# A change to a kernel

A Trainium2 kernel in raw Bass. Each change is traced through the code before it is run; then its result is given, and at the end why.

## The inputs

From the reference program:

~~~python
D_MODEL = 2048
BATCH = 1
SEQ = 512
DEPTH = 1
D_MIX = D_MODEL
SSM_WIDTH = D_MIX // 2
SSM_GROUP = 16
SSM_GROUPS = SSM_WIDTH // SSM_GROUP
SSM_STATE = 64
SSM_CHUNK = 128
DIFF_WIDTH = D_MIX // 4
DIFF_HEADS = 4
DIFF_HEAD_DIM = DIFF_WIDTH // (2 * DIFF_HEADS)
DIFF_V_DIM = 2 * DIFF_HEAD_DIM
XATTN_WIDTH = D_MIX - SSM_WIDTH - DIFF_WIDTH
XATTN_HEADS = 4
XATTN_HEAD_DIM = XATTN_WIDTH // XATTN_HEADS
MEM_TOKENS = 256
ROPE_THETA = 10000.0
Q_BLOCK = 128
NORM_EPS = 1e-6
MASK_VALUE = -1e30
_first_inputs = first_inputs
_narrow_inputs = first_inputs
CHUNK = 64
MIX_WIDTH = D_MODEL
CONV_WIDTH = MIX_WIDTH // 2
CONV_GROUPS = 16
CONV_K = 3
GLA_WIDTH = MIX_WIDTH - CONV_WIDTH
GLA_HEADS = 4
GLA_DK = GLA_WIDTH // 2
GLA_HEAD_K = GLA_DK // GLA_HEADS
GLA_HEAD_V = GLA_WIDTH // GLA_HEADS
GLA_RANK = 16
GLA_TAU = 16.0
EPS = 1e-6
SPLIT_SIZES = (CONV_WIDTH, CONV_WIDTH, CONV_WIDTH, CONV_WIDTH,
               GLA_DK, GLA_DK, GLA_WIDTH, GLA_WIDTH, GLA_RANK)
N_KV = 4
def setup_inputs(seed=0):
    out = dict(first_inputs(seed))
    for name, value in second_inputs(seed + 1).items():
        if name != "x":
            out[name + "_2"] = value
    for name, value in third_inputs(seed + 2).items():
        if name != "x":
            out[name + "_3"] = value
    return out
def setup_inputs(seed=0):
    import zlib
    import numpy as np
    out = dict(_drawn_inputs(seed))
    spreads = {}
    factors = {'norm_g_2': 8.0,
     'conv_b_2': 8.0,
     'gla_w_up_2': 8.0,
     'gla_b_gate_2': 64.0,
     'gla_norm_g_2': 49.886}
    for name, (base, spread) in spreads.items():
        noise = np.random.default_rng([zlib.crc32(name.encode()), seed]).standard_normal(out[name].shape)
        drawn = base * np.exp(spread * noise) if base else spread * noise
        out[name] = __import__('jax').numpy.asarray(drawn.astype(out[name].dtype))
    for name, factor in factors.items():
        out[name] = (out[name] * factor).astype(out[name].dtype)
    return out
~~~

## The kernel

This version passes the check below. Parts that the changes do not touch are left out, as marked.

~~~python
import concourse.bass as bass
from concourse import mybir
from contextlib import ExitStack
import math
F32 = mybir.dt.float32
F32R = mybir.dt.float32r
I32 = mybir.dt.int32
ALU = mybir.AluOpType
ACT = mybir.ActivationFunctionType
AX = mybir.AxisListType
P = 128
SEQ = 512
# ... lines 13 to 35 left out
        self.eng, self.sem, self.n = eng, sem, 0
# ... lines 37 to 58 left out
        before = self.freed[b]
# ... lines 60 to 64 left out
        b, _, before, _ = self.at[stage, key]
# ... lines 66 to 75 left out
        b, _, _, after = self.at[stage, key]
        return self.free[b], after
    def half_released(self, stage, key=0):
        b, _, _, after = self.at[stage, key]
# ... lines 80 to 99 left out
    return out
S_G, S_H, S_N = 64, 16, 64
S_W = S_G * S_H
S_L = P // S_H
S_B = SEQ // S_L
S_CG = P // S_H
S_C = S_G // S_CG
DF_H, DF_D, DF_V = 4, 64, 128
XA_H, XA_D, MEM = 4, 128, 256
LAMBDA_INIT = 0.8 - 0.6 * math.exp(-0.3 * 0)
MAGIC = 1.5 * 2.0 ** 23
TWO_PI = (6.28125, 1.93500518798828125e-3, 3.01991598196e-7)
PI_DOWN = 3.1415925
def block1(K):
    nc, T, ps, bk = K.nc, K.T, K.ps, K.bk
    hT, yT, X = K.A_kt, K.B_kt, K.X
    Bf, Xf = K.B, X.rearrange("p t d -> p (t d)")
    h_hi, h_lo = K.A_parts.rearrange("p (k t) -> p k t", t=SEQ), K.X_parts.rearrange("p t (k c) -> p t k c", c=P)
    mem_rows = Bf[:, 0:2 * D].rearrange("p (t d) -> p t d", d=D)
    memT = Bf[:, 2 * D:4 * D].rearrange("p (k m) -> p k m", m=MEM)
    norm_pre, norm_mem, b_glu = K.keep(KT), K.keep(KT), K.keep(8)
    subln, nlam, lamp = K.keep(1), K.keep(1), K.keep(2)
    invf = K.keep(1)
    d_skip = K.keep(S_G // 4)
    sgn = K.keep(2)
    mem_rstd = K.keep(MEM // P)
    mx, sums, rs = K.keep(2, 2), K.keep(4, 2), K.keep(2, 2)
    oss = K.keep(TT)
    a = K.arena()
    mk, mv = a("mk", XA_H, MEM), a("mv", MEM // P, XA_H * XA_D)
    setup_at = a.at[0]
    qr, kr = a("q", 2, SEQ), a("k", 2, SEQ)
    e = a("e", 2, 2, SEQ)
    pT = a("pT", 2, SEQ)
    obuf = a("o", TT, P)
    raw_at = a.at[0]
    raw = a("raw", 2, SEQ)
    v = a("v", 2, TT, DF_V)
    us = K.arena(raw_at)("us", 4, SEQ)
    ropeC, ropeS = a("cos", SEQ), a("sin", SEQ)
    tri, perm = a("tri", SEQ), a("perm", P)
    rope_at = a.at[0]
    rope_t = a("rope_t", 2, SEQ)
    u2_at = a.at[0]
    U2f, ybuf = a("U2", 2, S_CG * S_B), a("ybuf", 2, SEQ)
    vst_at = a.at[0]
    vst = a("vst", 2, S_B, S_G // 2)
    vt = K.reset
    s_ = K.arena(setup_at)
    pb_re, pb_im = s_("pb_re", S_G, S_L), s_("pb_im", S_G, S_L)
    pc_re, pc_im = s_("pc_re", S_G, S_L + 1), s_("pc_im", S_G, S_L + 1)
    z_re, z_im = s_("z_re", S_G), s_("z_im", S_G)
    inm = s_("inm", S_CG, P)
    krows, no_taps = s_("krows", 2, 2, P), s_("no_taps", 4, P)
    four_of = [slice(32 * a_, 32 * a_ + S_H) for a_ in range(4)]
    craw = s_("craw", 2, 3 * S_N)
    lam = s_("lam", 3, 8, S_G // 2)
    assert s_.at[0] <= raw_at
    braw = K.arena(u2_at)("braw", 4, S_CG * S_H)
    t = K.arena(0, Bf)
# ... lines 160 to 166 stand in the diff
    C2 = [t(f"C2{i}", 2, S_CG // 2, P) for i in range(2)]
    U2 = [U2f[:, i, :] for i in range(2)]
    ych = K.work[:, vst_at:vst_at + S_C * SEQ].rearrange("p (c s) -> p c s", s=SEQ)
    ych_hi, ych_lo = (K.work_parts[:, i * S_C * SEQ:(i + 1) * S_C * SEQ].rearrange("p (c s) -> p c s", s=SEQ) for i in range(2))
    sig = rope_t
    w = K.arena(vst_at)
    sq_act, sq_vec = w("sq_act", D), w("sq_vec", D)
    diag = K.arena(u2_at + 2 * SEQ)("diag", TT, P)
    half = K.arena(u2_at + 3 * SEQ)("half", SEQ)
    pos_i = K.arena(u2_at + SEQ)("pos_i", SEQ).bitcast(I32)
    w = K.arena(rope_at)
    ang, kk_ = w("ang", SEQ), w("turns", SEQ)
    w = K.arena(rope_at)
    scan_1, scan_2 = w("scan_1", 2, 8, S_G // 2), w("scan_2", 2, 8, S_G // 2)
    w = K.arena()
    araw = w("araw", 2, 2 * S_N)
    logdt = w("logdt", S_G)
    lqk = w("lqk", 4, DF_D)
    lqk_j = w("lqk_j", DF_D)
    tm = [w(f"tm{i}", S_G) for i in range(14)]
    pw_t = w("pw_t", 4 * S_G)
    w = K.arena()
    mix, gain_post, junk = w("mix", TT, D), w("gain_post", D), w("junk", 4, NC)
    U_d = nc.dram_tensor("u_blocks", (P, S_G, S_B), F32).ap()
    KD = nc.dram_tensor("taps", (S_H, S_G, 2 * P), F32).ap()
    CA_d = nc.dram_tensor("out_matrices", (S_C, P, S_CG * P), F32).ap()
    Y_d = nc.dram_tensor("y_channels", (S_G, S_H, S_L, S_B), F32).ap()
    col, c0 = {}, 0
    for n, wd in (("us", S_W), ("gs", S_W), ("qd", 512), ("kd", 512), ("vd", 512), ("gd", 512), ("qx", 512), ("gx", 512)):
        col[n] = c0
        c0 += wd
    W, WM, WG = T["w_in"][0], T["w_mem_kv"][0], T["w_glu"][0]
    def tile(name, i):
        st = ("tile", 1, name, i)
        if name == "mk":
            K.tile(st, [(WM, i * P, P)], "T", P, memT, MEM)
        elif name == "mv":
            K.tile(st, [(WM, 512 + i * P, P)], "N", P, memT, MEM)
        elif name == "glu":
            K.tile(st, [(WG, i * P, P)], "T", P, ych_hi, SEQ, kt=8, lo=ych_lo)
        else:
            K.tile(st, [(W, col[name] + i * P, P)], "T", P, h_hi, SEQ, lo=h_lo)
        return st
    ut = [tile("us", i) for i in range(S_C)]
    K.paired_tiles[1] = ut[0:2]
    script = [("x_rstd", 0), ("x_turn", 0), ("x_sq", 2), ("x_rstd", 1), ("x_turn", 1), ("x_rstd", 2), ("x_parts", 0), ("x_turn", 2),
              ("x_rstd", 3), ("x_parts", 1), ("split", ut[0], 0), ("split", ut[0], 1), ("pair", ut[0], 0), ("x_turn", 3),
              ("b1_tables", 0), ("x_parts", 2), ("split", ut[1], 0), ("split", ut[1], 1), ("pair", ut[1], 0), ("x_parts", 3),
              ("ss_0", 0), ("pair", ut[0], 1), ("pair", ut[1], 1)]
    mt = [t_ for h in range(XA_H) for t_ in (tile("mk", h), tile("mv", h))]
    K.tiles[mt[0]]["after"] += [(("m_turn", tt), k4) for tt in range(2) for k4 in range(KT // 4)]
    gates = [tile("gd", h) for h in range(DF_H)] + [tile("gx", h) for h in range(XA_H)]
    qt = [[tile(n, h) for n in ("qd", "kd", "vd")] for h in range(DF_H)]
    xt = [tile("qx", h) for h in range(XA_H)]
    gs = [tile("gs", i) for i in range(8)]
    glu = [tile("glu", i) for i in range(8)]
    script += [ut[0], ("ss_1", 0), ut[1], ("ss_2", 0), ("m_rstd", 0), ("m_rstd", 1), ut[2], ("m_turn", 0), ("ss_3", 0), ut[3],
               ("m_turn", 1), ut[4], ("powers", 0)]
    rounds = [[("sp_c", c - 2)] * (0 <= c - 2) + [("sp_b", c - 1)] * (0 <= c - 1 < S_C) + [("sp_a", c)] * (c < S_C)
              + [("sp_k", c - 1)] * (0 <= c - 1 < S_C)
              for c in range(S_C + 2)]
# ... lines 228 to 238 left out
    K.mids[qt[0][1]], K.mids[qt[0][2]] = [("rope", 0, 0)], [("rope", 0, 1)]
# ... lines 240 to 261 left out
    p2 = [("sp_d", c) for c in range(S_C)]
# ... lines 263 to 265 left out
        K.mids[tq] = [("vturn", h)] + attention_steps(n)
        script += [tq] + attention_steps(n + 1)
        K.mids[tk] = [("rope", h + 1, 0), p2.pop(0)]
        script += [tk] + attention_steps(n + 2)
        K.mids[tv] = [("rope", h + 1, 1), p2.pop(0)]
        script += [tv] + attention_steps(n + 3)
        n += 4
    K.mids[xt[0]] = [("vturn", DF_H - 1)] + attention_steps(n)
    script += [xt[0], p2.pop(0)] + attention_steps(n + 1)
    K.mids[xt[1]] = attention_steps(n + 2)
    script += [xt[1], p2.pop(0)] + attention_steps(n + 3)
    n += 4
    assert not p2 and units[n][0] == "x"
    script.append(("y_back", 0))
    for t_ in gs[0:2] + [xt[2]] + gs[2:4] + [xt[3]] + gs[4:8]:
        K.mids[t_] = attention_steps(n) if n < len(units) + 3 else []
        script.append(t_)
        if n + 1 < len(units) + 3:
            script += attention_steps(n + 1)
        n += 2
        if t_ == gs[2]:
            script.append(("gelu", 0))
    assert n >= len(units) + 3
    K.mids[gs[7]] = K.mids[gs[7]] + [("ych_parts", 0)]
    K.wo_order[1] = [4, 5, 6, 7, 0, 1, 2, 3]
    script += [("mix_parts", 1, g) for g in (4, 5, 6, 7)]
    for i, t_ in enumerate(glu):
        script.append(t_)
        if i % 2 == 1:
            script.append(("mix_parts", 1, i // 2))
    script += [("wo", 1, n) for n in range(4)] + [("final", 1, tt) for tt in range(TT)]
    for st in script + [m for ms in K.mids.values() for m in ms]:
        kind = st[0]
        if kind == "x_turn":
            K.uses[st] = [(k4, "S", 2) for k4 in range(KT // 4)]
        elif kind == "m_turn":
            K.uses[st] = [(k4, "S", 1) for k4 in range(KT // 4)]
        elif kind in ("ss_0", "vturn"):
            K.uses[st] = [(0, "S", 1)]
        elif kind == "sp_a":
            K.uses[st] = [("c", "S", 1)]
        elif kind == "sp_b":
            K.uses[st] = [(("i", j), "S", 1) for j in range(2)] + [("k", "S", 1)]
        elif kind == "sp_c":
            K.uses[st] = [(0, "S", 1)]
        elif kind == "sp_d":
            K.uses[st] = [(r, "S", 1) for r in range(2)]
        elif kind == "rope":
            K.uses[st] = [(0, "S", 1)]
        elif kind == "at_s":
            K.uses[st] = [(c, "S", 1) for c in range(2)] if units[st[1]][0] == "d" else [(0, "S", 2)]
        elif kind in ("at_t", "at_v", "at_o"):
            K.uses[st] = [(0, "S", 1)]
    s_pre, s_par, s_tab = K.sem("norm_pre_loaded"), K.sem("b1_params"), K.sem("b1_tables")
    s_mem, s_mem_scaled = K.sem("mem_loaded"), K.sem("mem_rows_scaled")
    K.s_mem = s_mem
    s_tb = K.sem("setup_loads")
    s_zero, s_zst = K.sem("zero_taps"), K.sem("zero_taps_stored")
    s_sa, s_sv = K.sem("setup_act"), K.sem("setup_vec")
    s_pow = K.sem("powers_ready")
    s_u = [K.sem(f"u_stored{i}") for i in range(4)]
    s_ul = [K.sem(f"u_block_loaded{i}") for i in range(2)]
    s_bc = [K.sem(f"bc_loaded{i}") for i in range(2)]
    s_ba, s_ca = K.sem("b_powers_ready"), K.sem("c_powers_ready")
    s_kr = K.sem("taps_ready")
    s_kst, s_cst = K.sem("taps_stored"), K.sem("out_matrices_stored")
    s_scand = K.sem("scan_done")
    s_p2 = [K.sem(f"pass2_loaded{i}") for i in range(2)]
    s_yst = [K.sem(f"y_stored{i}") for i in range(2)]
    s_yb = K.sem("y_back")
    s_gelu, s_chi, s_clo = K.sem("gelu_ready"), K.sem("channels_upper_ready"), K.sem("channels_lower_ready")
    s_rope = K.sem("roped")
    s_score, s_exp, s_w = K.sem("b1_scores"), K.sem("b1_exps"), K.sem("b1_weights")
    s_oss, s_ort = K.sem("b1_head_squares"), K.sem("b1_head_root")
    s_on = K.sem("b1_head_normed")
    s_diag = K.sem("row_scales_ready")
    s_back, s_fg = K.sem("x_back_1"), K.sem("norm_post_loaded")
    def sp_start(sp):
        for tt in range(MEM // P):
            sp.dma_start(mem_rows[:, tt, :], T["mem"][0, tt * P:(tt + 1) * P, :]).then_inc(s_mem, 16)
    K.sp_start.append(sp_start)
    def pool_params(pool):
        n = 0
        vec_of = lambda ap: ap.rearrange("o (k p) -> p (o k)", p=P)
        with nc.allow_non_contiguous_dma(reason="small per-channel parameters"):
            pool.dma_start(norm_pre, vec_of(T["norm_pre"])).then_inc(s_pre, 16)
            for j, n_ in enumerate(("ssm_a_re", "ssm_a_im")):
                for r in range(2):
                    pool.dma_start(araw[0:S_G, j, r * S_N:(r + 1) * S_N], T[n_][0]).then_inc(s_tb, 16)
            pool.dma_start(logdt, T["ssm_log_dt"][0].partition_broadcast(P)).then_inc(s_tb, 16)
            for j, n_ in enumerate(("diff_lq1", "diff_lk1", "diff_lq2", "diff_lk2")):
                pool.dma_start(lqk[:, j, :], T[n_][0].partition_broadcast(P)).then_inc(s_tb, 16)
            for dst, src in ((norm_mem, vec_of(T["norm_mem"])), (b_glu, vec_of(T["b_glu"])),
                             (subln, T["diff_subln"].rearrange("o d -> d o")), (invf, T["c_invf"]), (sgn, T["c_sgn"]),
                             *((d_skip[four_of[g // 2], S_C * (g % 2):S_C * (g % 2 + 1)],
                                T["ssm_d"][0, g::S_CG].rearrange("c h -> h c")) for g in range(S_CG))):
                pool.dma_start(dst, src).then_inc(s_par, 16)
                n += 16
        K.par_count[1] = n
    def load_bc(pool, c):
        i = c % 2
        g = slice(c * S_CG, (c + 1) * S_CG)
        f = lambda ap: ap[0, g].rearrange("g p h -> p g h")
        b3 = [braw[:, 2 * i + j, :].rearrange("p (g h) -> p g h", h=S_H) for j in range(2)]
        re, im = f(T["ssm_b_re"]), f(T["ssm_b_im"])
        for dst, src in ((b3[0][0:64], re), (b3[0][64:128], im), (b3[1][0:64], im), (b3[1][64:128], re)):
            pool.dma_start(dst, src).then_inc(s_bc[i], 16)
        cre, cim = (T[n][0, g].rearrange("g h p -> (g h) p") for n in ("ssm_c_re", "ssm_c_im"))
        for j, src in enumerate((cre, cim, cre)):
            pool.dma_start(craw[:, i, j * S_N:(j + 1) * S_N], src).then_inc(s_bc[i], 16)
    def pool_tables(pool, st):
        pool.wait_ge(*bk.filled(("x_turn", TT - 1), KT // 4 - 1))
        nc.gpsimd.memset(no_taps[0:S_H, :, :], 0.0).then_inc(s_zero, 1)
        pool.dma_start(pos_i, T["positions"][0].partition_broadcast(P)).then_inc(s_tab, 16)
        load_bc(pool, 0)
        pool.wait_ge(s_zero, 1)
        for c in range(2 * S_C):
            pool.dma_start(KD[:, c * S_CG // 2:(c + 1) * S_CG // 2, 0:P], no_taps[0:S_H, :, :]).then_inc(s_zst, 16)
        load_bc(pool, 1)
        pool.dma_start(tri, T["c_tri"]).then_inc(s_tab, 16)
        pool.dma_start(perm, T["c_perm"]).then_inc(s_tab, 16)
    def pool_tile(pool, st):
        _, _, name, i = st
        if name == "us":
            pool.wait_ge(*bk.released(st))
            dst = U_d.rearrange("(j h) g b -> g h j b", h=S_H)
            src = us[:, i % 4, :].rearrange("p (j b) -> p j b", b=S_B)
            for g in range(S_CG):
# ... lines 394 to 400 stand in the diff
            pool.wait_ge(s_zst, 32 * S_C)
        for a_ in range(4):
            g = c * S_CG + 2 * a_
            pool.dma_start(KD[:, g:g + 2, P:2 * P], krows[four_of[a_], c % 2, :, :]).then_inc(s_kst, 16)
    def pool_sp_a(pool, st):
        if st[1] == 0:
            pool.wait_ge(*bk.filled(("m_turn", 1), KT // 4 - 1))
            load_blocks(pool, 0)
    def pool_sp_b(pool, st):
        c = st[1]
        pool.wait_ge(s_ca, c + 1)
        pool.dma_start(CA_d[c].rearrange("p (g m) -> p g m", m=P), ca[:, :, S_H:]).then_inc(s_cst, 16)
        if c + 2 < S_C:
            load_bc(pool, c + 2)
# ... lines 415 to 421 stand in the diff
    def load_pass2(pool, c):
        i = c % 2
        t3 = T2[i].rearrange("p (g m) -> p g m", m=P)
        for j in range(S_L):
            pool.dma_start(t3[j * S_H:(j + 1) * S_H],
                           KD[:, c * S_CG:(c + 1) * S_CG, P - j * S_H:2 * P - j * S_H]).then_inc(s_p2[i], 16)
        by_half = CA_d[c].rearrange("p (q r m) -> p q r m", r=2, m=P)
        for r in range(2):
            for s in range(2):
                pool.dma_start(C2[i][64 * r:64 * r + 64, s, :, :], by_half[64 * s:64 * s + 64, :, r, :]).then_inc(s_p2[i], 16)
        pool.dma_start(U2[i], U_d[:, c * S_CG:(c + 1) * S_CG, :].rearrange("p g b -> p (g b)")).then_inc(s_p2[i], 16)
    def pool_scan(pool, st):
        if st[1] > 0:
            return
        pool.wait_ge(*bk.released(("sp_c", S_C - 1)))
        pool.wait_ge(s_kst, 64 * S_C)
        pool.wait_ge(s_cst, 16 * S_C)
        load_pass2(pool, 0)
        load_pass2(pool, 1)
    def pool_sp_d(pool, st):
        c = st[1]
        for r in range(2):
            pool.wait_ge(*bk.released(st, r))
        dst = Y_d.rearrange("g o i b -> i o g b")
        for i in range(S_L):
            pool.dma_start(dst[i, :, c * S_CG:(c + 1) * S_CG, :],
                           ybuf[i * S_H:(i + 1) * S_H, c % 2, :].rearrange("p (g b) -> p g b", b=S_B)).then_inc(s_yst[c % 2], 16)
        if c + 2 < S_C:
            load_pass2(pool, c + 2)
    def pool_y_back(pool, st):
        for i in range(2):
            pool.wait_ge(s_yst[i], 16 * S_L * S_C // 2)
        for c in range(S_C):
            pool.dma_start(ych[:, c, :], Y_d[c * S_CG:(c + 1) * S_CG].rearrange("g o i b -> (g o) (i b)")).then_inc(s_yb, 16)
    def pool_wo(pool, st):
        if st[2] == 0:
            pool.wait_ge(K.y_done, K.y_base[1] + KT)
            for tt in range(TT):
                pool.dma_start(X[:, tt, :], T["x"][0, tt * P:(tt + 1) * P, :]).then_inc(s_back, 16)
            pool.dma_start(gain_post, T["norm_post"][0].partition_broadcast(P)).then_inc(s_fg, 16)
    def turn_rows(pe, st, rows, scale):
        for k4 in range(KT // 4):
            bk.take(pe, st, k4)
            for j in range(4):
                kk = 4 * k4 + j
                mm = nc.tensor.matmul(ps(st, k4)[:, j * P:(j + 1) * P], lhsT=rows[:, kk * P:(kk + 1) * P], rhs=scale, start=True,
                                      stop=True)
            mm.then_inc(bk.full_sem(st, k4), 1)
    def pe_x_turn(pe, st):
        tt = st[1]
        pe.wait_ge(s_diag, tt + 1)
        turn_rows(pe, st, X[:, tt, :], diag[:, tt, :])
    def pe_m_turn(pe, st):
        tt = st[1]
        for k4 in range(KT // 4):
            pe.wait_ge(s_mem_scaled, tt * (KT // 4) + k4 + 1)
            bk.take(pe, st, k4)
            for j in range(4):
                kk = 4 * k4 + j
                mm = nc.tensor.transpose(ps(st, k4)[:, j * P:(j + 1) * P], mem_rows[:, tt, kk * P:(kk + 1) * P], K.ident[:, :])
            mm.then_inc(bk.full_sem(st, k4), 1)
    def first_tile_waits(pe, kk, pair):
        if kk % 4 == 0:
            for tt in (2 * pair, 2 * pair + 1):
                pe.wait_ge(*bk.released(("x_turn", tt), kk // 4))
    def pe_ss_0(pe, st):
        pe.wait_ge(s_tb, n_tb)
        bk.take(pe, st)
        for j in range(2):
            mm = nc.tensor.transpose(ps(st)[:, j * S_G:(j + 1) * S_G], araw[0:S_G, j, :], K.ident[0:S_G, 0:S_G])
        mm.then_inc(bk.full_sem(st), 1)
    n_tb = 16 * 9
    def pe_sp_a(pe, st):
        c = st[1]
        pe.wait_ge(s_bc[c % 2], 16 * 7 * (c // 2 + 1))
        bk.take(pe, st, "c")
        for j in range(2):
            mm = nc.tensor.transpose(ps(st, "c")[:, j * P:(j + 1) * P], craw[:, c % 2, j * S_N:j * S_N + P], K.ident[:, :])
        mm.then_inc(bk.full_sem(st, "c"), 1)
    def pe_sp_b(pe, st):
        c = st[1]
        pe.wait_ge(s_ba, c + 1)
        for j in range(2):
            bk.take(pe, st, ("i", j))
            for g in range(4 * j, 4 * j + 4):
                mm = nc.tensor.transpose(ps(st, ("i", j))[:, (g % 4) * P:(g % 4 + 1) * P],
                                         ba[:, g * S_L:(g + 1) * S_L, :], K.ident[:, :])
            mm.then_inc(bk.full_sem(st, ("i", j)), 1)
        pe.wait_ge(s_ca, c + 1)
        bk.take(pe, st, "k")
        bst = bsts[c % 2]
        for e_ in range(2):
            for a_ in range(4):
                mm = nc.tensor.matmul(ps(st, "k")[four_of[a_], e_ * P:(e_ + 1) * P], lhsT=bst[:, 2 * a_ + e_, :], rhs=ca[:, 2 * a_ + e_, 0:P],
                                      start=True, stop=True)
        mm.then_inc(bk.full_sem(st, "k"), 1)
    def pe_sp_c(pe, st):
        c = st[1]
        for j in range(2):
            pe.wait_ge(*bk.released(("sp_b", c), ("i", j)))
        pe.wait_ge(s_ul[c % 2], 16 * (c // 2 + 1))
        bk.take(pe, st)
        for q in range(S_CG // 2):
            for s in range(2):
                at_ = slice((4 * s + q) * S_B, (4 * s + q + 1) * S_B)
# ... lines 527 to 533 stand in the diff
        if c == 0:
            pe.wait_ge(s_scand, 1)
        pe.wait_ge(s_p2[c % 2], 16 * 13 * (c // 2 + 1))
        for r in range(2):
            bk.take(pe, st, r)
        for q in range(S_CG // 2):
            cols = [ps(st, r)[:, q * S_B:(q + 1) * S_B] for r in range(2)]
            for r in range(2):
                g = 2 * q + r
                nc.tensor.matmul(cols[r], lhsT=T2[c % 2][:, g * P:(g + 1) * P], rhs=U2[c % 2][:, g * S_B:(g + 1) * S_B], start=True,
                                 stop=False)
            for s in range(2):
                for r in range(2):
                    rows = slice(64 * r, 64 * r + 64)
                    mm = nc.tensor.matmul(cols[r][:, 1:S_B], lhsT=C2[c % 2][rows, s, q, :],
                                          rhs=vst[rows, s, 0:S_B - 1, 4 * c + q], start=False, stop=(s == 1))
                    if q == S_CG // 2 - 1 and s == 1:
                        mm.then_inc(bk.full_sem(st, r), 1)
    def pe_rope(pe, st):
        _, h, j = st
        pe.wait_ge(s_tab, 48)
        pe.wait_ge(*bk.released(("tile", 1, ("qd", "kd")[j], h)))
        bk.take(pe, st)
        nc.tensor.matmul(ps(st), lhsT=perm[:, :], rhs=raw[:, j, :], start=True, stop=True).then_inc(bk.full_sem(st), 1)
    def pe_vturn(pe, st):
        pe.wait_ge(*bk.released(("tile", 1, "vd", st[1])))
        bk.take(pe, st)
        for tt in range(TT):
            mm = nc.tensor.transpose(ps(st)[:, tt * P:(tt + 1) * P], vt[:, tt * P:(tt + 1) * P], K.ident[:, :])
        mm.then_inc(bk.full_sem(st), 1)
    def pe_at_s(pe, st):
        u = st[1]
        kind, h, qb = units[u]
        t_ = slice(qb * P, (qb + 1) * P)
        if kind == "d":
            pe.wait_ge(s_rope, 2 * h + 2)
            for c in range(2):
                r = slice(64 * c, 64 * c + 64)
                bk.take(pe, st, c)
                nc.tensor.matmul(ps(st, c)[:, 0:(qb + 1) * P], lhsT=qr[r, h % 2, t_], rhs=kr[r, h % 2, 0:(qb + 1) * P],
                                 start=True, stop=True).then_inc(bk.full_sem(st, c), 1)
        else:
            if qb == 0:
                pe.wait_ge(*bk.released(("tile", 1, "qx", h)))
                pe.wait_ge(*bk.released(("tile", 1, "mk", h)))
            bk.take(pe, st)
            nc.tensor.matmul(ps(st)[:, 0:MEM], lhsT=qr[:, h % 2, t_], rhs=mk[:, h, :], start=True,
                             stop=True).then_inc(bk.full_sem(st), 1)
    def pe_at_t(pe, st):
        u = st[1]
        kind, h, qb = units[u]
        if kind == "d":
            pe.wait_ge(s_w, u + 1)
        else:
            pe.wait_ge(s_exp, 32 + u - 15)
        bk.take(pe, st)
        for kt in range(qb + 1 if kind == "d" else MEM // P):
            mm = nc.tensor.transpose(ps(st)[:, kt * P:(kt + 1) * P], e4[u % 2][0][:, kt * P:(kt + 1) * P], K.ident[:, :])
        mm.then_inc(bk.full_sem(st), 1)
    e4 = [[e[:, p, c, :] for c in range(2)] for p in range(2)]
# ... lines 594 to 615 left out
    def act_tile(act, L, st):
# ... lines 617 to 624 left out
        if name == "us" and i >= 4:
            act.wait_ge(s_u[i % 4], 16 * S_CG * (i // 4))
        if name == "qd" and i == 0:
            for j in range(4):
                act.wait_ge(s_u[j], 32 * S_CG)
# ... lines 630 to 638 left out
        if name == "gs" and i == 0:
            for r in range(2):
                act.wait_ge(*bk.filled(("sp_d", S_C - 1), r))
        act.wait_ge(*bk.filled(st))
        if name == "us":
            ins = nc.scalar.activation(us[:, i % 4, :].rearrange("p (j b) -> p j b", b=S_B),
# ... lines 645 to 677 left out
    def act_m_rstd(act, L, st):
        tt = st[1]
        r1 = mem_rstd[:, tt:tt + 1]
        if tt == 0:
            act.wait_ge(K.s_mem, 16 * (MEM // P))
        nc.scalar.activation(sq_act, mem_rows[:, tt, :], ACT.Square, accum_out=r1).then_inc(K.s_ss, 1)
        act.wait_ge(K.s_ms, TT + tt + 1)
        nc.scalar.activation(r1, r1, ACT.Sqrt).then_inc(K.s_rt, 1)
    def act_x_parts(act, L, st):
        tt = st[1]
        src = ("x_turn", tt)
        if tt == 0:
            act.wait_ge(s_pre, 16)
        for k4 in range(KT // 4):
            act.wait_ge(*bk.filled(src, k4))
            for j in range(4):
                kk = 4 * k4 + j
                ins = nc.scalar.activation(h_hi[:, kk, tt * P:(tt + 1) * P], ps(src, k4)[:, j * P:(j + 1) * P], ACT.Copy,
                                           scale=norm_pre[:, kk:kk + 1])
            ins.then_inc(bk.free_sem(src, k4), 1)
    def act_ss_0(act, L, st):
        act.wait_ge(s_tb, n_tb)
        nc.scalar.activation(tm[0], logdt, ACT.Exp).then_inc(s_sa, 1)
    def act_ss_2(act, L, st):
        act.wait_ge(s_sv, 1)
        nc.scalar.activation(tm[1], tm[1], ACT.Exp).then_inc(s_sa, 1)
        nc.scalar.activation(lamp, lamp, ACT.Exp).then_inc(s_sa, 1)
        act.wait_ge(s_sv, 2)
        nc.scalar.activation(tm[4], tm[3], ACT.Sin).then_inc(s_sa, 1)
        nc.scalar.activation(tm[5], tm[3], ACT.Sin, scale=0.5).then_inc(s_sa, 1)
    def act_powers(act, L, st):
        act.wait_ge(s_pw, 1)
        for j in range(S_L):
            L(nc.scalar.activation(pb_re[:, :, j], pc_re[:, :, S_L - 1 - j], ACT.Copy))
            L(nc.scalar.activation(pb_im[:, :, j], pc_im[:, :, S_L - 1 - j], ACT.Copy, scale=sgn[:, 0:1]))
        L.settle()
        act.wait_ge(s_pw, 2)
        L(nc.scalar.activation(pc_re, pc_re, ACT.Copy, scale=sgn[:, 1:2]))
        L(nc.scalar.activation(pc_im, pc_im, ACT.Copy, scale=-1.0))
        L.settle()
        act.sem_inc(s_pow, 1)
    def act_vturn(act, L, st):
        h = st[1]
        if h >= 2:
            act.wait_ge(*bk.filled(("at_v", at["d", h - 2, TT - 1])))
        act.wait_ge(*bk.filled(st))
        nc.scalar.activation(v[:, h % 2, :, :], ps(st).rearrange("p (t c) -> p t c", c=P), ACT.Copy).then_inc(bk.free_sem(st), 1)
    def act_rope_tab(act, L, st):
        act.wait_ge(s_sv, 3)
        nc.scalar.activation(ropeS, ang, ACT.Sin).then_inc(s_sa, 1)
        nc.scalar.activation(half, ang, ACT.Sin, scale=0.5).then_inc(s_sa, 1)
    def act_sp_b(act, L, st):
        c = st[1]
        for j in range(2):
            act.wait_ge(*bk.filled(st, ("i", j)))
            if c >= 1 and j == 0:
                act.wait_ge(*bk.filled(("sp_c", c - 1)))
            nc.scalar.activation(inm[:, 4 * j:4 * j + 4, :].rearrange("p g m -> p (g m)"), ps(st, ("i", j)),
                                 ACT.Copy).then_inc(bk.free_sem(st, ("i", j)), 1)
        act.wait_ge(*bk.filled(st, "k"))
        act.wait_ge(s_zst, 32 * S_C)
        if c >= 2:
            act.wait_ge(s_kst, 64 * (c - 1))
        for a_ in range(4):
            ins = nc.scalar.activation(krows[four_of[a_], c % 2, :, :].rearrange("p e m -> p (e m)"), ps(st, "k")[four_of[a_], 0:2 * P], ACT.Copy)
            if a_ < 3:
                L(ins)
        ins.then_inc(bk.free_sem(st, "k"), 1)
    def act_sp_c(act, L, st):
        c = st[1]
        act.wait_ge(*bk.filled(st))
        nc.scalar.activation(vst[:, :, :, 4 * c:4 * c + 4].rearrange("p s b q -> p s q b"),
                             ps(st).rearrange("p (s q b) -> p s q b", s=2, b=S_B), ACT.Copy).then_inc(bk.free_sem(st), 1)
    def act_sp_d(act, L, st):
        c = st[1]
        if c >= 2:
            act.wait_ge(s_yst[c % 2], 16 * S_L * (c // 2))
        pairs_ = ybuf[:, c % 2, :].rearrange("p (q r b) -> p q r b", r=2, b=S_B)
        for r in range(2):
            act.wait_ge(*bk.filled(st, r))
            nc.scalar.activation(pairs_[:, :, r, :], ps(st, r)[:, 0:SEQ // 2].rearrange("p (q b) -> p q b", b=S_B),
                                 ACT.Copy).then_inc(bk.free_sem(st, r), 1)
    def act_gelu(act, L, st):
        act.wait_ge(s_yb, 16 * S_C)
        for c in range(S_C):
            nc.scalar.activation(ych[:, c, :], ych[:, c, :], ACT.Gelu_apprx_tanh).then_inc(s_gelu, 1)
    def act_ych_parts(act, L, st):
        act.wait_ge(*bk.filled(("at_v", len(units) - 1)))
        act.wait_ge(s_gelu, S_C)
        for c in range(S_C):
            nc.scalar.activation(ych_hi[:, c, :], ych[:, c, :], ACT.Copy).then_inc(s_chi, 1)
    def act_at_s(act, L, st):
        u = st[1]
        kind, h, qb = units[u]
        if kind == "d":
            for c in range(2):
                act.wait_ge(*bk.released(st, c))
                x = e4[u % 2][c][:, 0:(qb + 1) * P]
                nc.scalar.activation(x, x, ACT.Exp, bias=mx[:, u % 2, c:c + 1], scale=-1.0,
                                     accum_out=sums[:, u % 4, c:c + 1]).then_inc(s_exp, 1)
        else:
            act.wait_ge(s_score, u - 15)
            act.wait_ge(*bk.filled(("at_t", u - 2)))
            nc.scalar.activation(e4[u % 2][0][:, 0:MEM], ps(st)[:, 0:MEM], ACT.Exp, bias=mx[:, u % 2, 0:1],
                                 scale=XA_D ** -0.5, accum_out=sums[:, u % 4, 0:1]).then_inc(s_exp, 1)
            act.wait_ge(s_exp, 32 + u - 15)
            act.sem_inc(bk.free_sem(st), 1)
    def act_at_t(act, L, st):
        u = st[1]
        kind, h, qb = units[u]
        n = (qb + 1) * P if kind == "d" else MEM
        if u >= 2:
            act.wait_ge(*bk.filled(("at_v", u - 2)))
        act.wait_ge(*bk.filled(st))
        nc.scalar.activation(pT[:, u % 2, 0:n], ps(st)[:, 0:n], ACT.Copy).then_inc(bk.free_sem(st), 1)
    def act_at_n(act, L, st):
        i = st[1] // TT
        if i < DF_H:
            act.wait_ge(s_oss, i + 1)
            nc.scalar.activation(oss, oss, ACT.Sqrt, scale=1.0 / DF_V, bias=K.eps[:, 0:1]).then_inc(s_ort, 1)
    def act_wo_row(act, st, tt):
        c = wo_columns(st)
        act.wait_ge(*bk.filled(st, tt))
        K.act_square(act, st, tt, ps(st, tt)[:, 0:c.stop - c.start])
        act.wait_ge(K.s_sq, K.squared[0])
        act.sem_inc(bk.free_sem(st, tt), 1)
    K.act_wo_row[1] = K.act_row_square[1] = act_wo_row
# ... lines 805 to 814 left out
    def vec_scale(vec, L, r1, no, rows=None):
# ... lines 816 to 878 left out
    def vec_ss_3(vec, L, st):
        def op(fn, *a_):
            L(fn(*a_))
# ... lines 882 to 961 left out
    def vec_sp_a(vec, L, st):
        c = st[1]
        g = slice(c * S_CG, (c + 1) * S_CG)
        i = c % 2
        gh = lambda ap: ap[:, g].unsqueeze(2).to_broadcast([P, S_CG, S_H])
        b1, b2 = (braw[:, 2 * i + j, :].rearrange("p (g h) -> p g h", h=S_H) for j in range(2))
        t2 = tmp.rearrange("p a b -> p (a b)")
        x = t2[:, 0:S_CG * S_H].rearrange("p (g h) -> p g h", h=S_H)
        x2 = t2[:, S_CG * S_H:2 * S_CG * S_H].rearrange("p (g h) -> p g h", h=S_H)
# ... lines 971 to 986 left out
        four = [P, S_CG, S_L, S_H]
        ba4 = ba.rearrange("p (g j) h -> p g j h", j=S_L)
        x4 = t2[:, 0:S_CG * S_L * S_H].rearrange("p (g j h) -> p g j h", j=S_L, h=S_H)
# ... lines 990 to 996 left out
        four = [P, S_CG, S_L + 1, S_H]
        ca4 = ca.rearrange("p g (j h) -> p g j h", h=S_H)
        x4 = t2[:, 0:S_CG * (S_L + 1) * S_H].rearrange("p (g j h) -> p g j h", j=S_L + 1, h=S_H)
        cs, cw_ = (ps(("sp_a", c), "c")[:, j * P:(j + 1) * P].rearrange("p (g h) -> p g h", h=S_H) for j in range(2))
        vec.wait_ge(*bk.filled(st, "c"))
        if c >= 1:
            vec.wait_ge(*bk.filled(("sp_b", c - 1), "k"))
            vec.wait_ge(s_cst, 16 * c)
# ... lines 1005 to 1011 left out
    def vec_sp_k(vec, L, st):
        c = st[1]
        g = slice(c * S_CG, (c + 1) * S_CG)
        x = tmp.rearrange("p a b -> p (a b)")[:, 0:2 * S_H].rearrange("p (e h) -> p e h", h=S_H)
        three = [S_H, 2, S_H]
        for r in four_of:
            L(nc.vector.tensor_tensor(x[r], d_skip[r, c::S_C].unsqueeze(2).to_broadcast(three),
# ... lines 1019 to 1021 left out
        for r in four_of:
            k0 = krows[r, c % 2, :, 0:S_H]
            ins = nc.vector.tensor_tensor(k0, k0, x[r], ALU.add)
            if r is not four_of[3]:
                L(ins)
        ins.then_inc(s_kr, 1)
        vec.wait_ge(s_kr, c + 1)
    def carry(vec, L, dst, src, lam_re, lam_im, n):
        t1, t2 = scan_1[:, :, 0:n, :], scan_2[:, :, 0:n, :]
        L(nc.vector.tensor_tensor(t1, src, lam_re.unsqueeze(1).to_broadcast([P, 2, n, S_G // 2]), ALU.mult))
        for s in range(2):
            L(nc.vector.tensor_tensor(t2[:, s], src[:, 1 - s], lam_im[s], ALU.mult))
        L.settle()
        L(nc.vector.tensor_tensor(t1, t1, t2, ALU.add))
        L.settle()
        L(nc.vector.tensor_tensor(dst, dst, t1, ALU.add))
        L.settle()
    by_chunk = vst.rearrange("p s (c i) q -> p s c i q", i=8)
    def vec_scan(vec, L, st):
        part = st[1]
        if part == 0:
            vec.wait_ge(*bk.released(("sp_c", S_C - 1)))
        def factors(k, n):
            rep = [P, n, S_G // 2]
            return lam[:, 0, k:k + 1, :].to_broadcast(rep), [lam[:, 1 + s, k:k + 1, :].to_broadcast(rep) for s in range(2)]
        if part < 3:
            for i in (1 + 3 * part, 2 + 3 * part, 3 + 3 * part):
                if i < 8:
                    carry(vec, L, by_chunk[:, :, :, i, :], by_chunk[:, :, :, i - 1, :], *factors(0, 8), 8)
        if part == 3:
            for c in range(1, 8):
                carry(vec, L, by_chunk[:, :, c:c + 1, 7, :], by_chunk[:, :, c - 1:c, 7, :], *factors(7, 1), 1)
        if part > 3:
            for i in range(0, 4) if part == 4 else range(4, 7):
                carry(vec, L, by_chunk[:, :, 1:8, i, :], by_chunk[:, :, 0:7, 7, :], *factors(i, 7), 7)
        if part == 5:
            vec.sem_inc(s_scand, 1)
    def vec_rope(vec, L, st):
        _, h, j = st
        vec.wait_ge(*bk.filled(st))
        if h >= 2 and j == 0:
            vec.wait_ge(*bk.filled(("at_s", at["d", h - 2, TT - 1]), 1))
        o, x = (qr, kr)[j][:, h % 2, :], rope_t[:, j, :]
        L(nc.vector.tensor_tensor(o, raw[:, j, :], ropeC[:, :], ALU.mult))
        nc.vector.tensor_tensor(x, ps(st), ropeS[:, :], ALU.mult).then_inc(bk.free_sem(st), 1)
        vec.wait_ge(*bk.released(st))
        L.settle()
        L(nc.vector.tensor_tensor(o, o, x, ALU.add))
        L.settle()
        vec.sem_inc(s_rope, 1)
    def vec_ych_parts(vec, L, st):
        for c in range(S_C):
            vec.wait_ge(s_chi, c + 1)
            nc.vector.tensor_tensor(ych_lo[:, c, :], ych[:, c, :], ych_hi[:, c, :], ALU.subtract).then_inc(s_clo, 1)
    def vec_tile(vec, L, st):
        _, _, name, i = st
        if name == "glu":
            vec.wait_ge(*bk.released(st))
            s_ = sig[:, i % 2, :]
            L(nc.vector.tensor_tensor(s_, ych[:, i, :], s_, ALU.mult))
            L.settle()
            y = yT[:, i, :].rearrange("p (b j) -> p j b", j=S_L)
            nc.vector.tensor_tensor(y, y, s_.rearrange("p (j b) -> p j b", b=S_B), ALU.mult).then_inc(K.y_done, 1)
    def vec_at_s(vec, L, st):
        u = st[1]
        kind, h, qb = units[u]
        nk = (qb + 1) * P
        if u == 0:
            vec.wait_ge(s_kst, 64 * S_C)
        if kind == "d":
            if u >= 2:
                vec.wait_ge(*bk.filled(("at_t", u - 2)))
            for c in range(2):
                vec.wait_ge(*bk.filled(st, c))
                m = mx[:, u % 2, c:c + 1]
                nc.vector.tensor_tensor_reduce(e4[u % 2][c][:, 0:nk], ps(st, c)[:, 0:nk], tri[:, SEQ - nk:SEQ], -1.0, 3e38,
                                               ALU.add, ALU.min, m).then_inc(bk.free_sem(st, c), 1)
        else:
            m = mx[:, u % 2, 0:1]
            vec.wait_ge(s_exp, 32 + u - 17 if u >= 18 else 2 * (u - 1))
            vec.wait_ge(*bk.filled(st))
            nc.vector.tensor_reduce(m, ps(st)[:, 0:MEM], AX.X, ALU.max).then_inc(bk.free_sem(st), 1)
            vec.wait_ge(*bk.half_released(st))
            nc.vector.tensor_scalar(m, m, -XA_D ** -0.5, None, ALU.mult).then_inc(s_score, 1)
    def vec_at_w(vec, L, st):
        u = st[1]
        kind, h, qb = units[u]
        nk = (qb + 1) * P
        vec.wait_ge(s_exp, 2 * u + 2)
        r = rs[:, u % 2, :]
        L(nc.vector.reciprocal(r, sums[:, u % 4, :]))
        L.settle()
        L(nc.vector.tensor_tensor(r[:, 1:2], r[:, 1:2], nlam, ALU.mult))
        e0, e1 = (e4[u % 2][c][:, 0:nk] for c in range(2))
        L(nc.vector.tensor_scalar(e0, e0, r[:, 0:1], None, ALU.mult))
        L.settle()
        nc.vector.scalar_tensor_tensor(e0, e1, r[:, 1:2], e0, ALU.mult, ALU.add).then_inc(s_w, 1)
    def vec_at_v(vec, L, st):
        u = st[1]
        kind, h, qb = units[u]
        if qb == 0 and u >= TT:
            vec.wait_ge(*bk.filled(("at_o", u - 1)))
        vec.wait_ge(*bk.filled(st))
        if kind == "d":
            nc.vector.tensor_copy(obuf[:, qb, :], ps(st)[:, 0:P]).then_inc(bk.free_sem(st), 1)
        else:
            r = rs[:, u % 2, 0:1]
            vec.wait_ge(s_exp, 32 + u - 15)
            L(nc.vector.reciprocal(r, sums[:, u % 4, 0:1]))
            L.settle()
            nc.vector.tensor_scalar(obuf[:, qb, :], ps(st)[:, 0:P], r, None, ALU.mult).then_inc(bk.free_sem(st), 1)
        vec.wait_ge(*bk.released(st))
    def vec_at_n(vec, L, st):
        u = st[1]
        i = u // TT
        if i < DF_H:
            for tt in range(TT):
                L(nc.vector.tensor_tensor_reduce(rope_t[:, 0, 0:P], obuf[:, tt, :], obuf[:, tt, :], 1.0, 0.0, ALU.mult, ALU.add,
                                                 oss[:, tt:tt + 1]))
                L.settle()
            vec.sem_inc(s_oss, 1)
            vec.wait_ge(s_ort, i + 1)
            L(nc.vector.reciprocal(oss, oss))
            L.settle()
            L(nc.vector.tensor_tensor(obuf, obuf, oss.unsqueeze(2).to_broadcast([P, TT, P]), ALU.mult))
            L.settle()
        vec.sem_inc(s_on, 1)
    def vec_at_o(vec, L, st):
        u = st[1]
        i = u // TT
        vec.wait_ge(*bk.filled(st))
        y = yT[:, 8 + i, :]
# ... lines 1154 to 1168 left out
    K.vec_wo_row[1] = vec_wo_row
# ... lines 1170 to 1177 left out
    K.y_base[1] = K.y_count
    K.y_count += KT
    K.mix_parts[1] = (K.A_parts.rearrange("p (k t) -> p k t", t=SEQ), K.B_parts.rearrange("p (k t) -> p k t", t=SEQ))
    K.sq_junk[1], K.wo_releases[1] = junk, 2
    K.wo_src[1] = (T["w_out"][0], yT)
    K.params[1] = pool_params
# ... lines 1184 to 1187 left out
    K.mix_wait[1] = mix_wait
# ... lines 1189 to 1198 left out
    K.stage("vec", tile1=vec_tile, x_rstd=vec_x_rstd, x_parts=vec_x_parts, m_rstd=vec_m_rstd, m_turn=vec_m_turn, ss_1=vec_ss_1,
            ss_3=vec_ss_3, powers=vec_powers, lam=vec_lam, rope_tab=vec_rope_tab, sp_a=vec_sp_a, sp_k=vec_sp_k,
            scan=vec_scan, rope=vec_rope, ych_parts=vec_ych_parts, at_s=vec_at_s, at_w=vec_at_w, at_v=vec_at_v, at_n=vec_at_n,
            at_o=vec_at_o, final1=vec_final)
# ... lines 1203 to 1212 left out
def block2(K):
# ... lines 1214 to 1227 left out
    K.norm_parts[2], K.norm_gain_wait[2] = norm_parts, norm_gain_wait
    a = K.arena()
# ... lines 1230 to 1246 left out
    a = K.arena()
# ... lines 1248 to 1255 left out
    K.norm_gain[2] = (norm_g, None)
# ... lines 1257 to 1269 left out
    K.paired_tiles[2] = [script[-1], ("tile", 2, "gk", 0)]
# ... lines 1271 to 1278 left out
        K.mids[t[3]], K.mids[t[4]] = [("gla_u", h)], [("gla_o", h)]
# ... lines 1280 to 1285 left out
    K.wo_order[2] = [4, 5, 6, 7, 0, 1, 2, 3]
    mix_at = 4 * D + P
    K.mix_early[2] = (8, K.work_parts[:, mix_at:mix_at + 8 * NC].rearrange("p (k t) -> p k t", t=SEQ))
# ... lines 1289 to 1322 left out
        K.par_count[2] = n
# ... lines 1324 to 1572 left out
    K.vec_wo_row[2] = vec_wo_row
# ... lines 1574 to 1583 left out
    K.act_wo_row[2], K.act_row_square[2], K.act_row_square_2[2] = act_wo_row, act_square_whole, act_square_scaled
# ... lines 1585 to 1588 left out
    K.sq_junk[2] = K.hn[:, 1, :].rearrange("p (a c) -> p a c", c=NC)
    K.mix_parts[2] = (K.B_parts.rearrange("p (k t) -> p k t", t=SEQ), K.A_parts.rearrange("p (k t) -> p k t", t=SEQ))
    K.y_base[2] = K.y_count
    K.mix_wait[2] = lambda act, g: act.wait_ge(K.y_done, K.y_base[2] + (8 if g >= 4 else KT))
    K.y_count += 16
    K.params[2] = pool_params
    K.stage("pool", norm2=pool_norm, wo2=pool_wo)
    K.wait_gain[2] = lambda vec: vec.wait_ge(s_par, K.par_count[2])
    K.stage("pe", gla_gate=pe_gate, gla_kt=pe_kt, gla_u=pe_u, gla_o=pe_o, gla_t=pe_ot)
    K.stage("act", tile2=act_tile, gla_gate=act_gate, gla_kt=act_kt, gla_o=act_o)
    K.stage("vec", tile2=vec_tile, gla_gate=vec_gate, gla_u=vec_u, gla_n=vec_n, gla_t=vec_t, final2=vec_final)
    K.wo_src[2] = (T["w_out_2"][0], yT)
# ... lines 1601 to 1621 left out
    K.mod = mod
# ... lines 1623 to 1627 left out
    K.s_mod = s_mod = K.sem("modulation_ready")
# ... lines 1629 to 1679 left out
    K.c_params = pool_params
# ... lines 1681 to 1684 left out
def block3(K):
# ... lines 1686 to 1694 left out
    K.norm_parts[3] = norm_parts
    K.norm_gain_wait[3] = lambda act, tt: act.wait_ge(s_bq, 1)
# ... lines 1697 to 1704 left out
    K.norm_gain[3] = (gain, K.mod[:, 0:KT])
    a = K.arena()
# ... lines 1707 to 1724 left out
    a2 = K.arena(cmp_mark)
# ... lines 1726 to 1733 left out
    x = K.arena(0, Xf)
# ... lines 1735 to 1741 left out
    rows = K.arena(0, Xf)
    rf, ra, rb, rM, re, rt = (rows(n, SEQ) for n in ("rf", "ra", "rb", "rM", "re", "rt"))
    s = K.arena(mark)
# ... lines 1745 to 1754 left out
    K.mix_early[3] = (8, K.work_parts[:, early_at:early_at + 6 * SEQ].rearrange("p (k t) -> p k t", t=SEQ))
# ... lines 1756 to 1787 left out
    K.paired_tiles[3] = [script[-1], ("tile", 3, "kvc", 0)]
# ... lines 1789 to 1840 left out
    K.wo_order[3] = [4, 5, 6, 7, 0, 1, 2, 3]
    K.wo_mids[3, 0] = {0: [num[3]], 2: [tr[3], ("mix_parts", 3, 3)], 4: [("wo_gate", 3, n) for n in range(4)]}
# ... lines 1843 to 1924 left out
        K.par_count[3] = n
# ... lines 1926 to 2156 left out
    after = [[(0, slice(0, 3 * P))], [(1, slice(0, 2 * P)), (2, slice(2 * P, 3 * P))]]
# ... lines 2158 to 2625 left out
    K.act_wo_row[3] = K.act_row_square[3] = K.act_wo_square
    K.vec_wo_row[3] = vec_wo_row
# ... lines 2628 to 2648 left out
    K.sq_junk[3] = K.hn[:, 1, :].rearrange("p (a c) -> p a c", c=NC)
    K.mix_parts[3] = (K.A_parts.rearrange("p (k t) -> p k t", t=SEQ), K.B_parts.rearrange("p (k t) -> p k t", t=SEQ))
    K.wo_src[3] = (T["w_out_3"][0], yT)
    K.y_base[3] = K.y_count
# ... lines 2653 to 2656 left out
    K.mix_wait[3] = mix_wait
# ... lines 2658 to 2662 left out
    K.params[3] = all_params
    K.wait_gain[3] = wait_gain
    K.mix_src[3] = lambda g: [(slice(2 * g, 2 * g + 2), beside[:, 2 * g:2 * g + 2, :])] if g < 3 else \
# ... lines 2666 to 2672 left out
    K.stage("vec", tile3=vec_tile, mg_rows=vec_mg_rows, mg_scan=vec_mg_scan, mg_nat=vec_mg_nat, cmp_end=vec_cmp_end, nsa_s=vec_nsa_s, nsa_t=vec_nsa_t,
            nsa_w=vec_nsa_w, nsa_cs=vec_nsa_cs, nsa_cw=vec_nsa_cw, nsa_o=vec_nsa_o, ml_s=vec_ml_s, ml_n=vec_ml_n, ml_t=vec_ml_t,
            final3=vec_final)
# ... lines 2676 to 2680 left out
class Kit:
# ... lines 2682 to 2702 left out
    def sem(self, name):
        return self.ctx.enter_context(self.nc.semaphore(name))
    def arena(self, start=0, base=None):
        at = [start]
        region = self.work if base is None else base
        def take(name, *dims):
            n = math.prod(dims)
            ap = region[:, at[0]:at[0] + n]
            at[0] += n
            assert at[0] <= region.shape[1], (name, at[0])
            if len(dims) == 2:
                ap = ap.rearrange("p (a b) -> p a b", b=dims[1])
            elif len(dims) == 3:
                ap = ap.rearrange("p (a b c) -> p a b c", b=dims[1], c=dims[2])
            return ap
        take.at = at
        return take
# ... lines 2720 to 2730 left out
        self.tiles[st]["after"] += [(("norm", blk, tt), k4) for tt in range(rows) for k4 in range(KT // 4)]
def build(nc, T, out, blocks):
    with ExitStack() as ctx:
        K = Kit(nc, ctx, T)
        A, K.A_parts = K.rounded("A", KT * SEQ)
        B, K.B_parts = K.rounded("B", KT * SEQ)
        K.A, K.B = A, B
        K.A_kt = A.rearrange("p (k t) -> p k t", t=SEQ)
        K.B_kt = B.rearrange("p (k t) -> p k t", t=SEQ)
        K.memT = None
        X, K.X_parts = K.rounded("X", TT, D)
        K.X = X
        ring, ring_lo = K.rounded("ring", RING, SLOT)
        ring_hi = K.sb("ring_hi", RING, SLOT, dt=F32R)
        K.work, K.work_parts = K.rounded("work", WORK)
        K.ident = K.sb("ident", P)
        K.ones = K.sb("ones", P)
        K.reset = K.sb("reset", SEQ)
        K.eps = K.sb("eps", 1)
        K.rstd = K.sb("rstd", TT)
        K.blocks, K.modulated = list(blocks), False
        K.par = K.sb("par", PAR)
        K.hn = K.work[:, 0:2 * D].rearrange("p (a d) -> p a d", d=D)
        K.row_scale = {nxt: K.work[:, at:at + TT * P].rearrange("p (t c) -> p t c", c=P) for nxt, at in ((2, 6 * D), (3, 3 * D))}
        K.sq = K.sb("square_sums", TT, SUMS)
        K.sq_2 = K.work[:, 4 * D:4 * D + TT * SUMS].rearrange("p (t n) -> p t n", n=SUMS)
        K.out_squared = K.work[:, 4 * D + TT * SUMS:4 * D + TT * SUMS + TT]
        K.rstd_out = K.sb("rstd_out", TT)
# ... lines 2759 to 2761 left out
        K.bk = bk = Banks(full, free)
# ... lines 2763 to 2766 left out
        K.s_const = K.sem("constants_ready")
# ... lines 2768 to 3329 left out
~~~

## The check

Each version is built for the chip and then run in the instruction-level simulator with its race detector on. The run must end, and the outputs must be finite and agree with the reference within bounds. A version can fail by a data race, a semaphore race, a deadlock, NaN or inf, wrong values, a read of memory that it has not written, or a refusal by the build. The simulator fills memory that was never written with NaN and refuses most reads of bytes that still belong to an earlier tile.

## Change 1, to the kernel above

~~~diff
--- before.py
+++ after.py
@@ -160,7 +160,7 @@
     ba = t("ba", S_CG * S_L, S_H)
     ca = t("ca", S_CG, (S_L + 1) * S_H)
     tmp = t("tmp", S_CG * (S_L + 1), S_H)
-    ublk = t("ublk", S_CG * S_B)
+    ublks = [t("ublk", S_CG * S_B), K.arena(u2_at + 2 * SEQ)("ublk_1", S_CG * S_B)]
     bsts, bsw = [s_("bst_1", S_CG, S_H), t("bst_0", S_CG, S_H)], t("bsw", S_CG, S_H)
     t = K.arena(0, Bf)
     T2 = [t(f"T2{i}", S_CG * P) for i in range(2)]
@@ -394,7 +394,7 @@
                 pool.dma_start(dst[i * S_CG + g], src[g * S_H:(g + 1) * S_H]).then_inc(s_u[i % 4], 16)
     def load_blocks(pool, c):
         pool.wait_ge(s_u[c % 4], 16 * S_CG * (c // 4 + 1))
-        pool.dma_start(ublk, U_d[:, c * S_CG:(c + 1) * S_CG, :].rearrange("p g b -> p (g b)")).then_inc(s_ul[c % 2], 16)
+        pool.dma_start(ublks[c % 2], U_d[:, c * S_CG:(c + 1) * S_CG, :].rearrange("p g b -> p (g b)")).then_inc(s_ul[c % 2], 16)
     def store_taps(pool, c):
         pool.wait_ge(s_kr, c + 1)
         if c == 0:
@@ -415,7 +415,8 @@
         if c >= 1:
             store_taps(pool, c - 1)
             pool.wait_ge(*bk.filled(("sp_c", c - 1)))
-            load_blocks(pool, c)
+        if c + 1 < S_C:
+            load_blocks(pool, c + 1)
     def pool_sp_k(pool, st):
         if st[1] == S_C - 1:
             store_taps(pool, S_C - 1)
@@ -527,7 +528,7 @@
                 for r in range(2):
                     g = 2 * q + r
                     mm = nc.tensor.matmul(ps(st)[64 * r:64 * r + 64, at_], lhsT=inm[:, g, 64 * s:64 * s + 64],
-                                          rhs=ublk[:, g * S_B:(g + 1) * S_B], start=True, stop=True)
+                                          rhs=ublks[c % 2][:, g * S_B:(g + 1) * S_B], start=True, stop=True)
         mm.then_inc(bk.full_sem(st), 1)
     def pe_sp_d(pe, st):
         c = st[1]
~~~

### Trace

1. The diff, in order.
   - Hunk 1: `ublk` in `Bf` becomes `ublks`. Entry 0 keeps the old place, and entry 1 is 512 words of `K.work` at `u2_at + 2 * SEQ`.
   - Hunk 2: the load of chunk c writes `ublks[c % 2]`. `s_ul[c % 2]` is unchanged.
   - Hunk 3: `pool_sp_b` at c loads chunk c+1 if c+1 < 8, for c=0 also, instead of chunk c for c ≥ 1.
   - Hunk 4: the `sp_c` matmul takes its rhs from `ublks[c % 2]`.

2. Sizes. `S_L`=8, `S_B`=64, `S_CG`=8, `S_C`=8, so a block is 512 words. The list evaluates `t("ublk", ...)` once, between `tmp` and `bst_0`, so offsets in `Bf` do not move: 1024+1152+1152+512+128+128 = 4096 = 2D. Entry 1 lies within a range that `U2f` and `ybuf` already use, so the arena assertion holds. The slice is plain F32 from `K.work`, as is `inm`. Both have 128 partitions from 0, so the operand pair stays legal.

3. Who else holds words u2_at+1024 to u2_at+1536? `braw` is +0..512, `pos_i` +512..1024, `diag` +1024..1536, and `half` +1536..2048. `U2f` takes +0..1024 and `ybuf` +1024..2048. `vst` starts at +2048. `scan_1`/`scan_2`, `ang`/`turns` and `rope_t` end at `u2_at`. The new block therefore coincides exactly with `diag` and with `ybuf[:, 0, :]`.

4. Can the chunk 1 load overwrite `diag` while it is read? PE reads it in `turn_rows(pe, st, X[:, tt, :], diag[:, tt, :])`. Earlier in the script, Pool executes `pool.wait_ge(*bk.filled(("x_turn", TT - 1), KT // 4 - 1))`, which is the last group of the last turn. The Trainium skill's TensorE page says matmuls complete in program order, so every `diag` read has ended. `m_turn` uses `K.ident`, not `diag`. No printed line uses `diag` again.

5. Can `ybuf` slot 0 be written while chunk 7, the last odd one, is still being read? `act_sp_d` at c=0 waits for `bk.filled(st, r)`. PE's `sp_d` 0 first waits `s_scand`, and the vector engine raises that only after `released(("sp_c", S_C - 1))`. That release follows ACT's read of the filled `sp_c` 7. No overlap is possible there. `load_pass2` writes `U2f`, a different range, and also waits for the `sp_c` 7 release.

6. Slot reuse by hand.
   - `sp_a` 0 loads chunk 0 into entry 0, after the last `m_turn`.
   - `sp_b` 0 loads chunk 1 into entry 1, which is first use.
   - `sp_b` 1 waits for `sp_c` 0 filled, then loads chunk 2 into entry 0, whose reader was `sp_c` 0.
   - `sp_b` 4 waits for `sp_c` 3 filled, then loads chunk 5 into entry 1, whose reader was `sp_c` 3.
   - `sp_b` 6 waits for `sp_c` 5 and loads chunk 7; `sp_b` 7 waits for `sp_c` 6 and loads none.
   All eight chunks are loaded once, each after its slot's reader.

7. Semaphores: is `s_ul` met by foreign increments? Even chunks raise `s_ul[0]` to 16, 32, 48, 64, and odd ones `s_ul[1]`. PE waits for 16·(c//2+1). Chunk c+2 is issued after `sp_c` c filled, which itself waited for chunk c's count. Two loads in flight now use different semaphores, so the skill's DMA warning about two transfers sharing one does not bite.

8. Is there a cycle? In round r PE runs `sp_c` r−2, `sp_b` r−1, `sp_a` r. Pool's `sp_b` c waits for `sp_c` c−1, which needs chunk c−1, issued at Pool's `sp_b` c−2. `sp_c` 0 needs chunk 0 from `sp_a` 0. That order runs forward.

9. Is the data in `U_d` ready? Chunk c+1 waits `s_u[(c+1) % 4]` for 128 or 256. Tile 5's stores cannot raise `s_u[1]` early, because ACT waits for the first 128 before refilling that `us` slot. The wait now comes one round sooner, however, and Pool itself issues those stores. Chunk 5 is needed in round 5, chunk 6 in round 6, chunk 7 in round 7. Tiles 0 to 4 stand before `powers`. The placement of tiles 5 to 7 among the rounds is in left-out lines. A late placement would hang Pool; nothing printed shows one.

10. The riskiest new access is the chunk 1 DMA over `diag`, closed by the `x_turn` wait in `pool_tables`; the `ybuf` end is closed by `s_scand`. The remaining risk is the unseen tile order, as a deadlock. The forecast is a pass.

Verdict before the run: it passes the check (chance of passing: 88 in 100).

### Result

The version failed with a semaphore race.

~~~text
SemaphoreRace: Activation (I-17932) waits for semaphore $167 taps_stored >= 64, which can be met by Pool (I-1154) (incremented it to 16), Pool (I-1155) (incremented it to 32), Pool (I-1156) (incremented it to 48), Pool (I-1157) (incremented it to 64) and also by Pool (I-1171) (incremented it to 80), Pool (I-1172) (incremented it to 96), Pool (I-1173) (incremented it to 112), Pool (I-1174) (incremented it to 128): on hardware the wait may pass after either.
~~~

## Trying a fix

At chunk 2, ACT's `act.wait_ge(s_kst, 64 * (c - 1))` asks for 64. The four `store_taps` DMAs of chunk 0 raise `taps_stored` to 64; I-1171 to I-1174, chunk 1's stores, raise it to 80 through 128. Chunk 1's stores wait only for `s_kr`, neither for that ACT wait nor for chunk 0's completions, so increments from different DMA engines can mix. Before hunk 3, `load_blocks(pool, 1)` followed chunk 0's stores; its completion likely vouched for them through `s_ul[1]`, `sp_c` 1 and ACT's wait on `sp_c` 1. Now that load is issued at `sp_b` 0, before the stores. A repair must order each chunk's increments after the previous ones. A wait inside `store_taps` does so for all chunks, the last included, and keeps the early load.

~~~diff
--- before.py
+++ after.py
@@ -400,4 +400,6 @@
         if c == 0:
             pool.wait_ge(s_zst, 32 * S_C)
+        else:
+            pool.wait_ge(s_kst, 64 * c)
         for a_ in range(4):
             g = c * S_CG + 2 * a_
~~~

Before chunk c's stores, exactly 64·c has been issued on `s_kst`, so Pool's new wait has no foreign increment and later increments follow all that ACT's wait counts. The stores awaited are already issued and need nothing further from Pool, so the wait adds no cycle. `s_ul`, `s_bc`, `s_cst` and `s_u` recount cleanly. What remains is the placement of `us` tiles 5 to 7 in left-out lines, or another order the late load supplied; a pass is likely. Chance of passing: 87 in 100.

The patched version passed the check.

The run confirms that ordering each chunk's stores after the earlier chunks' completions removes the race; the patched version was not run on a chip. The patch cures the fault at every `store_taps` call and keeps the early loads. It gives up the overlap of one chunk's stores with the next's, and from `sp_b` 2 on Pool's `load_blocks(pool, c + 1)` stands behind that wait. That the old load vouched for chunk 0's stores stays an inference, and the tile order was a guess at left-out lines. The try's "must" is too strict: increments ordered after ACT's wait would be safe as well. A semaphore for each `krows` slot is another possible mend.

## Why change 1 failed

The rule: for a wait for at least a count of DMA increments that the waiting engine does not already know complete, an increment that it did not count is safe only when ordered after the wait, or after those increments. Issue order on one Pool queue gives neither, because nothing is ordered across the DMA engines that share the transfers. The added `pool.wait_ge(s_kst, 64 * c)` gives the second order.

A chip could be harmed (not run): the same page warns that two DMAs in flight on one semaphore can fill each other's count. ACT would then overwrite `krows` slot 0 while a lagging engine still reads it. The page meant is the Trainium skill's "DMA: Bandwidth & Descriptors".

The trace in hindsight. No step visited `s_kst`. Step 7 asked about foreign increments, but only for `s_ul`. Steps 6 to 8 checked the moved `load_blocks` for its own slot, count and cycle, assuming that nothing else relied on its place after `store_taps(pool, c - 1)`.

The printed code shows which order was lost. ACT at c waits for the stores of chunk c−2 and has already passed `sp_c` c−1. Formerly chunk c−1 was loaded in `sp_b` c−1, just after `store_taps(pool, c - 2)`. Now it is loaded in `sp_b` c−2, after `store_taps(pool, c - 3)` at most, one chunk short.

Step 10 ranked the `diag` overlap and the tile order as the risks, and both missed the fault. Steps 6 and 8 hold for the slots and the cycle of the loads.

To carry over. When a DMA is moved earlier on its queue, list the earlier DMAs whose completion its semaphore implied to later engines. Then recheck every partial-count wait on a semaphore which those earlier DMAs share with later ones.
